# A change to a kernel

A Trainium2 kernel in Tile for eight cores. Each change is traced through the code before it is run; then its result is given, and at the end why.

## The inputs

From the reference program:

~~~python
D_MODEL = 1024
BATCH = 1
SEQ = 1024
DEPTH = 1
PLE_DIM = 256
D_POOL = D_MODEL // 2
POOL_WINDOWS = (2, 4, 8, 16)
N_POOL_GROUPS = len(POOL_WINDOWS)
POOL_GROUP_DIM = D_POOL // N_POOL_GROUPS
SB_HEADS = 8
SB_HEAD_DIM = 64
D_SB = SB_HEADS * SB_HEAD_DIM
Q_BLOCK = 128
D_FF = ((8 * D_MODEL // 3 + 255) // 256) * 256
D_IN = D_POOL + 3 * D_SB + 2 * D_MODEL
RMS_EPS = 1e-6
kernel_name = "hybrid_pool_stickbreaking_gated_block"
_drawn_inputs = setup_float32
def setup_float32(seed: int = 0) -> dict:
    key = jax.random.key(0)
    ks = jax.random.split(key, 20)
    f32 = jnp.float32
    def nrm(k, shape, fan_in):
        return jax.random.normal(k, shape, f32) * (fan_in ** -0.5)
    def gain(k, shape):
        return jnp.ones(shape, f32) + 0.02 * jax.random.normal(k, shape, f32)
    return {
        "x": jax.random.normal(ks[0], (BATCH, SEQ, D_MODEL), f32),
        "p": jax.random.normal(ks[1], (DEPTH, BATCH, SEQ, PLE_DIM), f32),
        "norm_mix": gain(ks[2], (DEPTH, D_MODEL)),
        "w_in": nrm(ks[3], (DEPTH, D_MODEL, D_IN), D_MODEL),
        "w_pool": nrm(ks[4], (DEPTH, N_POOL_GROUPS, POOL_GROUP_DIM, POOL_GROUP_DIM), POOL_GROUP_DIM),
        "pool_scale": gain(ks[5], (DEPTH, D_POOL)),
        "w_branch_a": nrm(ks[6], (DEPTH, D_POOL, D_MODEL), D_POOL),
        "w_branch_b": nrm(ks[7], (DEPTH, D_SB, D_MODEL), D_SB),
        "w_out": nrm(ks[8], (DEPTH, D_MODEL, D_MODEL), D_MODEL),
        "norm_ffn": gain(ks[9], (DEPTH, D_MODEL)),
        "w_ffn_gate": nrm(ks[10], (DEPTH, D_MODEL, D_FF), D_MODEL),
        "w_ffn_up": nrm(ks[11], (DEPTH, D_MODEL, D_FF), D_MODEL),
        "w_ffn_down": nrm(ks[12], (DEPTH, D_FF, D_MODEL), D_FF),
        "norm_ple": gain(ks[13], (DEPTH, D_MODEL)),
        "w_ple_gate": nrm(ks[14], (DEPTH, D_MODEL, D_MODEL), D_MODEL),
        "w_ple_proj": nrm(ks[15], (DEPTH, PLE_DIM, D_MODEL), PLE_DIM),
        "norm_final": gain(ks[16], (D_MODEL,)),
    }
def setup_float32(seed=0):
    import zlib
    import numpy as np
    out = dict(_drawn_inputs(seed))
    spreads = {}
    factors = {'norm_mix': 4.624,
     'pool_scale': 6.54,
     'norm_ffn': 14.136,
     'norm_ple': 200.0,
     'norm_final': 23.438,
     'w_ple_gate': 23.144,
     'p': 8.0,
     'w_ple_proj': 8.0}
    for name, (base, spread) in spreads.items():
        noise = np.random.default_rng([zlib.crc32(name.encode()), seed]).standard_normal(out[name].shape)
        drawn = base * np.exp(spread * noise) if base else spread * noise
        out[name] = __import__('jax').numpy.asarray(drawn.astype(out[name].dtype))
    for name, factor in factors.items():
        out[name] = (out[name] * factor).astype(out[name].dtype)
    return out
def setup_inputs():
    return {k: jnp.asarray(v).astype(jnp.bfloat16) for k, v in setup_float32(0).items()}
~~~

## The kernel

This version passes the check below. Parts that the changes do not touch are left out, as marked.

~~~python
from concourse import mybir
import concourse.bass as bass
from concourse.libnrt import PhysicalAddress, logical_to_physical_core_id
from concourse.replica_groups import get_dma_mask_from_physical
BF = mybir.dt.bfloat16
F16 = mybir.dt.float16
F32 = mybir.dt.float32
AF = mybir.ActivationFunctionType
OP = mybir.AluOpType
GROUPS = [list(range(8))]
CORES = ("core_a", "core_b", "hbm")
WINDOWS = (2, 4, 8, 16)
# ... lines 13 to 18 stand in the diff
    return {
        "p": (None, None, CORES, None),
        "w_ffn_gate": (None, None, "hbm"),
        "w_ffn_up": (None, None, "hbm"),
        "w_ffn_down": (None, "hbm", None),
    }
def rank_phys(arm, r):
    return logical_to_physical_core_id(arm.logical - arm.logical % 8 + r, arm.node_id_4)
def kernel(tc, ins, outs):
    nc = tc.nc
    out = outs[0]
    x_d = ins["x"][0]
    p_d = ins["p"][0, 0]
    rows = lambda name: ins[name][0].rearrange("(k p) n -> p k n", p=128)
    w_in, w_ba, w_bb, w_out = rows("w_in"), rows("w_branch_a"), rows("w_branch_b"), rows("w_out")
    w_fg, w_fu, w_fd = rows("w_ffn_gate"), rows("w_ffn_up"), rows("w_ffn_down")
    w_pg, w_pp = rows("w_ple_gate"), rows("w_ple_proj")
    w_pool = ins["w_pool"][0].rearrange("g c d -> c g d")
    with tc.sbuf_pool(name="wts", bufs=1) as wp, \
         tc.sbuf_pool(name="cst", bufs=1) as cp, \
         tc.sbuf_pool(name="act", bufs=1) as ap, \
         tc.psum_pool(name="ps", bufs=1) as ps:
        def ps_z():
            return ps.tile([128, 1024], F32, name="z", tag="z", bufs=2)
        def ps_mm():
            return ps.tile([128, 512], F32, name="mm", tag="mm", bufs=2)
        def ps_tr():
            return ps.tile([128, 8, 128], BF, name="tr", tag="tr", bufs=1)
        def ps_av():
            return ps.tile([128, 512], F32, name="av", tag="av", bufs=1)
        def w4(shape, name):
            return wp.tile(shape, BF, name=name, tag="w4", bufs=NW)
        sg_a = ap.tile([128, 8, 2, 128], F16, name="sg_a")
        y_a8 = ap.tile([64, 8, 128], F16, name="y_a8")
        h2T = ap.tile([128, 2, 8, 128], F16, name="h2T")
        prcv = ap.tile([128, 1024], F32, name="prcv")
        o_all = ap.tile([128, 4, 8, 256], BF, name="o_all")
        Rt = ap.tile([128, 2, 128], F32, name="Rt")
        gv = cp.tile([32, 128], BF, name="gv")
        gv0 = cp.tile([32, 128], BF, name="gv0")
# ... lines 59 to 61 left out
        pidg = nc.gpsimd.partition_id()
        x_all = [ap.tile([128, 1024], BF, name=f"x{r}", tag="x2k", bufs=8) for r in range(8)]
        wq = w4([128, 8, 3, 64], "wq")
        wgt = w4([128, 8, 2, 128], "wgt")
        for r in range(8):
            nc.sync.dma_start(out=x_all[r][:], in_=x_d[r * 128:(r + 1) * 128, :])
            if r == 0:
                nc.sync.dma_start(out=gv0[0:8, :], in_=ins["norm_mix"].rearrange("o (c p) -> (o c) p", p=128))
            if r == 3:
                for s in range(3):
                    nc.sync.dma_start(out=wq[:, :, s, :], in_=w_in[:, :, bass.ds(pid * 64 + (512 + 512 * s), 64)])
        nc.sync.dma_start(out=gv[0:8, :], in_=ins["norm_mix"].rearrange("o (c p) -> (o c) p", p=128))
        nc.sync.dma_start(out=gv[8:16, :], in_=ins["norm_ffn"].rearrange("o (c p) -> (o c) p", p=128))
        nc.sync.dma_start(out=gv[16:24, :], in_=ins["norm_ple"].rearrange("o (c p) -> (o c) p", p=128))
        nc.sync.dma_start(out=gv[24:28, :], in_=ins["pool_scale"].rearrange("o (c p) -> (o c) p", p=128))
        for s in range(2):
            nc.sync.dma_start(out=wgt[:, :, s, :], in_=w_in[:, :, bass.ds(pid * 128 + (2048 + 1024 * s), 128)])
        wu = [w4([128, 8, 256], f"wu{j}") for j in range(2)]
        for j in range(2):
            nc.sync.dma_start(out=wu[j][:], in_=w_in[:, :, j * 256:(j + 1) * 256])
        wpool = wp.tile([128, 4, 128], BF, name="wpool")
        nc.sync.dma_start(out=wpool[:], in_=w_pool)
        wba = [w4([128, 2, 1024], f"wba{j}") for j in range(2)]
        for j in range(2):
            nc.sync.dma_start(out=wba[j][:], in_=w_ba[:, j * 2:j * 2 + 2])
        wbb = [w4([128, 2, 1024], f"wbb{j}") for j in range(2)]
        for j in range(2):
            nc.sync.dma_start(out=wbb[j][:], in_=w_bb[:, j * 2:j * 2 + 2])
        wo = [w4([128, 2, 1024], f"wo{j}") for j in range(4)]
        for j in range(4):
            nc.sync.dma_start(out=wo[j][:], in_=w_out[:, j * 2:j * 2 + 2])
        x_own = ap.tile([128, 1024], BF, name="x_own", tag="x2k", bufs=8)
        nc.sync.dma_start(out=x_own[:], in_=x_d[bass.ds(pid * 128, 128), :])
        p_sb = ap.tile([128, 256], BF, name="p_sb")
        nc.sync.dma_start(out=p_sb[:], in_=p_d)
        wpp = w4([128, 2, 1024], "wpp")
        nc.sync.dma_start(out=wpp[:], in_=w_pp)
        def gate(load, trigger):
# ... lines 100 to 124 stand in the diff
        nc.vector.memset(flag[:], 0.0)
        nc.vector.memset(flag[:, 0:1], 1.0)
        cw = cp.tile([128, 4, 128], F32, name="cw")
        nc.vector.memset(cw[:], 0.0)
        for g, w in enumerate(WINDOWS):
            for t in range(w - 1):
                nc.vector.memset(cw[:, g, t:t + 1], 1.0 / (t + 1) - 1.0 / w)
        kT = ap.tile([128, 1024], BF, name="kT")
        nc.vector.memset(kT[64:128, :], 0.0)
        qkT = ap.tile([128, 1024], BF, name="qkT")
        vp = ap.tile([128, 8, 128], BF, name="vp")
        nc.vector.memset(vp[:, :, 64:128], 0.0)
        junk = ap.tile([128, 1024], BF, name="junk", tag="junk")
        junkv = ap.tile([128, 1024], BF, name="junkv")
        def rstd_of(ms, n, name):
            r = ap.tile([128, n], F32, name=name)
            nc.gpsimd.tensor_tensor(out=r[:], in0=ms, in1=mhalf[:, 0:n], op=OP.pow)
            return r
        with tc.collective(replica_groups=GROUPS, shared_outs=[sg_a[:], y_a8[:], h2T[:], prcv[:], o_all[:], Rt[:]],
                           sems=8) as cc:
# ... lines 145 to 175 stand in the diff
                for k in range(8):
                    nc.tensor.matmul(mm[:, 0:256], lhsT=wq16[:, k, 0:128], rhs=hT[:, k, t0:t0 + 256],
                                     start=(k == 0), stop=(k == 7), skip_group_check=True)
                for j in range(2):
                    for k in range(8):
                        nc.tensor.matmul(mm[:, 256 + j * 64:320 + j * 64], lhsT=hT[:, k, t0 + j * 128:t0 + (j + 1) * 128],
                                         rhs=wq16[:, k, 128:192], start=False, stop=(k == 7), skip_group_check=True)
# ... lines 183 to 189 stand in the diff
            def attn_z(b):
                n = (b + 1) * 128
                z = ps_z() if b > 3 else ps_mm()
                lhs = qkT[:, b * 128:(b + 1) * 128]
                for c0 in range(0, n, 512):
                    c1 = min(c0 + 512, n)
                    last = c1 == n
                    nc.tensor.matmul(z[:, c0:c1], lhsT=lhs, rhs=kT[:, c0:c1], start=True, stop=not last, skip_group_check=True)
                    if last:
                        nc.tensor.matmul(z[:, n - 128:n], lhsT=idb[:], rhs=negm[:], start=False, stop=True, skip_group_check=True)
                zt[b] = z
            def attn_a(b, cuts=()):
                n = (b + 1) * 128
                z = zt[b]
                f = ap.tile([128, 1024], F32, name="f", tag="f", bufs=2)
                P = ap.tile([128, 1025], F32, name="P", tag="P", bufs=2)
                a = ap.tile([128, 1024], BF, name="a", tag="a", bufs=2)
                nc.gpsimd.memset(P[:, n:n + 1], 1.0)
                hi = n
                for lo in (*cuts, 0):
                    nc.scalar.activation(out=f[:, lo:hi], in_=z[:, lo:hi], func=AF.Sigmoid, scale=-0.125)
                    nc.vector.tensor_tensor_scan(out=P[:, lo:hi][:, ::-1], data0=f[:, lo:hi][:, ::-1], data1=f[:, lo:hi][:, ::-1],
                                                 initial=1.0 if hi == n else P[:, hi:hi + 1], op0=OP.mult, op1=OP.bypass)
                    eng = nc.gpsimd if b in (2, 4, 6) else nc.vector
                    eng.tensor_tensor(out=a[:, lo:hi], in0=P[:, lo + 1:hi + 1], in1=P[:, lo:hi], op=OP.subtract)
                    hi = lo
                at[b] = a
            def attn_y(b, cuts=()):
                if b % 4 == 0:
                    avs[0] = ps_av()
                o = avs[0][:, (b % 4) * 128:(b % 4 + 1) * 128]
                aT = ap.tile([128, 8, 128], BF, name="aT", tag="aT", bufs=2)
                tr = ps_tr()
                hi = b + 1
                for lo in (*[c // 128 for c in cuts], 0):
                    for j in range(lo, hi):
                        nc.tensor.transpose(tr[:, j, :], at[b][:, j * 128:(j + 1) * 128], idb[:])
                    nc.scalar.copy(out=aT[:, lo:hi, :], in_=tr[:, lo:hi, :])
                    for j in range(lo, hi):
                        nc.tensor.matmul(o, lhsT=vp[:, j, :], rhs=aT[:, j, :], start=(hi == b + 1 and j == lo), stop=(lo == 0 and j == hi - 1),
                                         skip_group_check=True)
                    hi = lo
                if b % 4 == 3:
                    nc.scalar.copy(out=y_s[:, b - 3:b + 1, :], in_=avs[0][0:64, :].rearrange("p (r t) -> p r t", r=4))
            def gains():
# ... lines 235 to 262 stand in the diff
            nc.tensor.transpose(gps2[:], gv[:], idb[0:32, 0:32])
            gT2 = cp.tile([128, 32], F32, name="gT2")
            nc.scalar.copy(out=gT2[:], in_=gps2[:])
            nc.scalar.activation(out=gT2[:, 8:16], in_=gps2[:, 8:16], func=AF.Copy, scale=S2)
            nc.scalar.activation(out=gT2[:, 16:24], in_=gps2[:, 16:24], func=AF.Copy, scale=S3)
# ... lines 268 to 288 stand in the diff
                for k in range(8):
                    nc.tensor.matmul(mm[:], lhsT=wg16[:, k, s * 128:(s + 1) * 128], rhs=hT[:, k, 16 + h * 512:528 + h * 512],
                                     start=(k == 0), stop=(k == 7))
                nc.scalar.activation(out=sg_s[:, h * 4:h * 4 + 4, s, :], in_=mm[:].rearrange("p (r t) -> p r t", r=4), func=AF.Sigmoid)
            ue = ap.tile([128, 4, 144], F32, name="ue")
            def pool_u(g2):
                mm = ps_mm()
                for g in range(2):
                    for k in range(8):
                        nc.tensor.matmul(mm[:, g * 144:(g + 1) * 144], lhsT=wu[g2][:, k, g * 128:(g + 1) * 128], rhs=hx[:, k, :],
                                         start=(k == 0), stop=(k == 7))
                nc.scalar.copy(out=ue[:, g2 * 2:g2 * 2 + 2, :], in_=mm[:, 0:288].rearrange("p (g t) -> p g t", g=2))
            poolT = ap.tile([128, 4, 128], F16, name="poolT")
            def pool_sums():
                prev = ue
                for g, w in enumerate(WINDOWS):
                    s = ap.tile([128, 4, 144], F32, name=f"s{w}", tag="s" + str(g % 2), bufs=1)
                    lo, sh = w - 1, w // 2
                    nc.gpsimd.tensor_tensor(out=s[:, g:4, lo:144], in0=prev[:, g:4, lo:144], in1=prev[:, g:4, lo - sh:144 - sh], op=OP.add)
                    nc.gpsimd.tensor_tensor(out=rec[:, g, :], in0=s[:, g, 16:144], in1=rec[:, g, :], op=OP.mult)
                    prev = s
                nc.gpsimd.tensor_tensor(out=poolT[:], in0=rec[:], in1=ue[:, :, 16:144], op=OP.subtract)
            yaT = ap.tile([128, 4, 128], F16, name="yaT")
            def y_a():
                mm = ps_mm()
                for g in range(4):
                    nc.tensor.matmul(mm[:, g * 128:(g + 1) * 128], lhsT=wpool[:, g, :], rhs=poolT[:, g, :], start=True, stop=True)
                for g in range(4):
                    nc.scalar.activation(out=yaT[:, g, :], in_=mm[:, g * 128:(g + 1) * 128], func=AF.Copy, scale=gT2[:, 24 + g:25 + g])
            def branch_a(j):
                mm = ps_mm()
                for c in range(4):
                    for k in range(4):
                        nc.tensor.matmul(mm[:, c * 128:(c + 1) * 128], lhsT=wba[k // 2][:, k % 2, (j * 4 + c) * 128:(j * 4 + c + 1) * 128],
                                         rhs=yaT[:, k, :], start=(k == 0), stop=(k == 3))
                nc.vector.tensor_tensor(out=ma[:, j * 4:j * 4 + 4, :], in0=mm[:].rearrange("p (c t) -> p c t", c=4),
                                        in1=sg_a[:, j * 4:j * 4 + 4, 0, :], op=OP.mult)
            def ple_proj():
                pp = ap.tile([128, 1024], F32, name="pp", tag="P", bufs=2)
                tr = ps_tr()
                for c in range(2):
                    nc.tensor.transpose(tr[:, c, :], p_sb[:, c * 128:(c + 1) * 128], idb[:])
                pT = ap.tile([128, 2, 128], BF, name="pT")
                nc.scalar.copy(out=pT[:], in_=tr[:, 0:2, :])
                for j in range(2):
                    mm = ps_mm()
                    for k in range(2):
# ... lines 336 to 349 stand in the diff
            pool_sums()
            gates(1, 0)
            attn_y(6)
            gates(0, 1)
            attn_y(7, (512,))
            i0 = cc.remote_dma_broadcast_einops(y_a8[:], y_s[:], remote_sem=cc.sems[SEM_Y], rearrange="R p S t -> S p R t")
            y_sent = cc.last_trigger
            cc.wait_inc(cc.sems[SEM_Y], i0, acquire=[y_a8[:]])
            gates(1, 1)
            i0 = cc.remote_dma_broadcast_einops(sg_a[:].rearrange("p r s t -> p r (s t)"), sg_s[:].rearrange("p r s t -> p r (s t)"),
                                                remote_sem=cc.sems[SEM_SG], rearrange="R p S f -> S p R f")
            cc.wait_inc(cc.sems[SEM_SG], i0, acquire=[sg_a[:]])
            y_a()
            ma = ap.tile([128, 8, 128], F32, name="ma", tag="sg_s")
            branch_a(0)
            branch_a(1)
            wfg, wfu, wfd, wpg = [], [], [], []
            late = []
            for j in range(6):
                ncol = 256 if j < 5 else 128
                for lst, src, nm in ((wfg, w_fg, "wfg"), (wfu, w_fu, "wfu")):
                    t = w4([128, 8, 256], f"{nm}{j}")
                    lst.append(t)
                    if j < 3:
                        ld = nc.sync.dma_start(out=t[:, :, 0:ncol], in_=src[:, :, j * 256:j * 256 + ncol])
                        if j == 0:
                            gate(ld, y_sent)
                    else:
                        late.append((t[:, :, 0:ncol], src[:, :, j * 256:j * 256 + ncol]))
            for j in range(6):
                nk = 2 if j < 5 else 1
                t = w4([128, 2, 1024], f"wfd{j}")
                late.append((t[:, 0:nk], w_fd[:, j * 2:j * 2 + nk]))
                wfd.append(t)
            for j in range(4):
                t = w4([128, 2, 1024], f"wpg{j}")
                late.append((t[:], w_pg[:, j * 2:j * 2 + 2]))
                wpg.append(t)
            gfin = cp.tile([128, 1024], BF, name="gfin")
            late.append((gfin[:], ins["norm_final"][:].unsqueeze(0).to_broadcast([128, 1024])))
            ybT = ap.tile([128, 4, 128], F16, name="ybT")
            y_v = y_a8[:].rearrange("p (c b) t -> p b c t", b=2)
            nc.vector.tensor_copy(out=ybT[0:64], in_=y_v[:, 0])
            nc.scalar.copy(out=ybT[64:128], in_=y_v[:, 1])
            mT = ap.tile([128, 8, 128], F16, name="mT", tag="x2k", bufs=8)
            for j in range(2):
                mm = ps_mm()
                for c in range(4):
                    for k in range(4):
                        nc.tensor.matmul(mm[:, c * 128:(c + 1) * 128], lhsT=wbb[k // 2][:, k % 2, (j * 4 + c) * 128:(j * 4 + c + 1) * 128],
                                         rhs=ybT[:, k, :], start=(k == 0), stop=(k == 3))
                mb = ap.tile([128, 4, 128], F32, name="mb", tag="sl", bufs=2)
# ... lines 402 to 438 stand in the diff
                mask = get_dma_mask_from_physical(arm.pa.phys, phys)
# ... lines 440 to 455 stand in the diff
                r = Rt[:].rearrange("p o t -> p (o t)").unsqueeze(1).to_broadcast([128, nch, 256])
                v = lambda t, c0: t[:, c0:c0 + w].rearrange("p (c t) -> p c t", c=nch)
                gs = ap.tile([128, 512], F32, name="gs", tag="sl", bufs=2)
                us = ap.tile([128, 512], F32, name="us", tag="us", bufs=2)
# ... lines 460 to 490 stand in the diff
                pa = PhysicalAddress.from_phys(phys, node_id=arm.node_id_4)
                mask = get_dma_mask_from_physical(arm.pa.phys, phys)
                cc.remote_dma(prcv[:], psend[:], remote_sem=cc.sems[SEM_PART], pid=pa.pnc, routing_id=pa.rid, dma_engine_mask=mask)
                cc.wait_inc(cc.sems[SEM_PART], bin(mask).count("1"), acquire=[prcv[:]])
# ... lines 495 to 531 stand in the diff
            for arm in tc.SwitchCoreId([mybir.EngineType.Pool, mybir.EngineType.SP]):
                r = arm.logical % 8
                if r == 0:
                    nc.sync.dma_start(out=out[0, 0:128, :], in_=o_s[:])
                    n = sum(bin(get_dma_mask_from_physical(rank_phys(arm, q), arm.pa.phys)).count("1") for q in range(1, 8))
                    for h in range(4):
                        sl = slice(h * 256, h * 256 + 256)
                        cc.wait_inc(cc.sems[SEM_O + h], n, acquire=[o_all[:, h, 1:8]])
                        nc.sync.dma_start(out=out[0, 128:1024, sl].rearrange("(r p) f -> p r f", p=128), in_=o_all[:, h, 1:8, :])
                else:
                    phys = rank_phys(arm, 0)
                    pa = PhysicalAddress.from_phys(phys, node_id=arm.node_id_4)
                    for h in range(4):
                        cc.remote_dma(o_all[:, h, r], o_s[:, h * 256:h * 256 + 256], remote_sem=cc.sems[SEM_O + h], pid=pa.pnc,
                                      routing_id=pa.rid, dma_engine_mask=get_dma_mask_from_physical(arm.pa.phys, phys))
~~~

## The check

Each version is built for the chip and then run in the instruction-level simulator with its race detector on. The run must end, and the outputs must be finite and agree with the reference within bounds. A version can fail by a data race, a semaphore race, a deadlock, NaN or inf, wrong values, a read of memory that it has not written, or a refusal by the build. The simulator fills memory that was never written with NaN and refuses most reads of bytes that still belong to an earlier tile. Tile gives a tile its slot at its first write; tiles of one tag take their slots in the order in which the code first writes them, while other ready work may be reordered; a deadlock over slots is found when the kernel is built. The race detector takes semaphore waits and drains, with what follows from them, as order. Queue order serves between TensorE's matmuls and transposes, except in the row-tile case below; on another engine it does not order a compute instruction's write after an earlier compute instruction's read, whatever the distance. It also counts as data races, when nothing orders them, two engines on one PSUM bank and 32-partition quadrant, reads included; two matmuls from different row tiles of one tiling mode into one bank and quadrant; and two Pool instructions in which different Q7 cores both read or both write the same 16 partitions, the cores being counted from each operand's start partition. A wait on an engine's compute instruction covers its earlier compute instructions. Most reads of SBUF or PSUM bytes last written under another tensor's name are refused, padding included.

## Change 1, to the kernel above

~~~diff
--- before.py
+++ after.py
@@ -13,6 +13,8 @@
 NEG = -1.0e30
 EPS = 1e-6
 NW = 16
+DVE_STATS, DVE_EVAC = (1, 3), (0, 2, 4, 6)
+WARM = 10
 SEM_SG, SEM_Y, SEM_H2, SEM_PART, SEM_O = 0, 1, 2, 3, 4
 S2, S3 = 1.0 / 16, 1.0 / 256
 def input_shard_spec():
@@ -100,25 +102,26 @@
             tc.add_manual_dep(load.ins, trigger.ins.name,
                               mybir.DependencyInfo(mybir.DependencyClass.Sync, mybir.DependencyReason.DATA),
                               reason="loads behind the exchange")
+        wz = cp.tile([128, 512], BF, name="wz")
+        nc.vector.memset(wz[:], 0.0)
         warm = cp.tile([128, 1], F32, name="warm")
         nc.vector.memset(warm[:], 0.0)
         nc.scalar.activation(out=warm[:], in_=warm[:], func=AF.Sigmoid)
+        wps = ps.tile([128, 512], F32, name="wps", tag="av", bufs=1)
+        for i in range(WARM):
+            nc.tensor.matmul(wps[:], lhsT=wz[:, 0:128], rhs=wz[:], start=True, stop=True)
         id16 = cp.tile([128, 128], F16, name="id16")
         idb = cp.tile([128, 128], BF, name="idb")
-        id32 = cp.tile([128, 128], F32, name="id32")
-        ones32 = cp.tile([128, 128], F32, name="ones32")
         negm = cp.tile([128, 128], BF, name="negm")
-        mhalf = cp.tile([128, 2], F32, name="mhalf")
+        mhalf = cp.tile([128, 1], F32, name="mhalf")
         nc.vector.memset(mhalf[:], -0.5)
-        nc.vector.memset(idb[:], 0.0)
-        nc.gpsimd.affine_select(out=idb[:], in_=idb[:], pattern=[[-1, 128]], compare_op=OP.not_equal,
-                                fill=1.0, base=0, channel_multiplier=1)
-        nc.vector.tensor_copy(out=id16[:], in_=idb[:])
-        nc.vector.memset(negm[:], 0.0)
+        for t in (id16, idb, negm):
+            nc.vector.memset(t[:], 0.0)
+        for t in (id16, idb):
+            nc.gpsimd.affine_select(out=t[:], in_=t[:], pattern=[[-1, 128]], compare_op=OP.not_equal,
+                                    fill=1.0, base=0, channel_multiplier=1)
         nc.gpsimd.affine_select(out=negm[:], in_=negm[:], pattern=[[-1, 128]], compare_op=OP.is_gt,
                                 fill=NEG, base=0, channel_multiplier=1)
-        nc.vector.tensor_copy(out=id32[:], in_=idb[:])
-        nc.vector.memset(ones32[:], 1.0)
         hT = ap.tile([128, 8, 1040], F16, name="hT", tag="hT")
         nc.vector.memset(hT[:, :, 0:16], 0.0)
         flag = cp.tile([128, 8], F32, name="flag")
@@ -145,31 +148,27 @@
             gT = cp.tile([128, 32], F32, name="gT")
             wq16 = wp.tile([128, 8, 192], F16, name="wq16")
             wg16 = wp.tile([128, 8, 256], F16, name="wg16")
-            def block_h(r2):
-                ms = ap.tile([128, 2], F32, name=f"ms{r2}")
-                for i in range(2):
-                    r = r2 * 2 + i
-                    if i == 0 or r in (3, 7):
-                        nc.scalar.activation(out=junk[:], in_=x_all[r][:], func=AF.Square, scale=1.0 / 32, accum_out=ms[:, i:i + 1])
-                    else:
-                        nc.vector.scalar_tensor_tensor(out=junkv[:], in0=x_all[r][:], scalar=1.0 / 1024, in1=x_all[r][:],
-                                                       op0=OP.mult, op1=OP.mult, accum_out=ms[:, i:i + 1])
-                nc.vector.tensor_scalar(out=ms[:], in0=ms[:], scalar1=EPS, scalar2=None, op0=OP.add)
-                rs = rstd_of(ms[:], 2, f"rs{r2}")
-                for i in range(2):
-                    r = r2 * 2 + i
-                    dg = ap.tile([128, 128], F16, name="dg", tag="dg", bufs=3)
-                    nc.vector.tensor_scalar(out=dg[:], in0=id16[:], scalar1=rs[:, i:i + 1], scalar2=None, op0=OP.mult)
-                    z = ps_z()
-                    for k in range(8):
-                        nc.tensor.matmul(z[:, k * 128:(k + 1) * 128], lhsT=x_all[r][:, k * 128:(k + 1) * 128], rhs=dg[:],
-                                         start=True, stop=True)
-                    dst = hT[:, :, 16 + r * 128:144 + r * 128]
-                    src = z[:].rearrange("p (k t) -> p k t", k=8)
-                    if i == 0:
-                        nc.vector.tensor_copy(out=dst, in_=src)
-                    else:
-                        nc.scalar.copy(out=dst, in_=src)
+            def block_h(r):
+                ms = ap.tile([128, 1], F32, name=f"ms{r}")
+                if r not in DVE_STATS:
+                    nc.scalar.activation(out=junk[:], in_=x_all[r][:], func=AF.Square, scale=1.0 / 32, accum_out=ms[:])
+                else:
+                    nc.vector.scalar_tensor_tensor(out=junkv[:], in0=x_all[r][:], scalar=1.0 / 1024, in1=x_all[r][:],
+                                                   op0=OP.mult, op1=OP.mult, accum_out=ms[:])
+                nc.gpsimd.tensor_scalar(out=ms[:], in0=ms[:], scalar1=EPS, scalar2=1.0, op0=OP.add, op1=OP.mult)
+                rs = rstd_of(ms[:], 1, f"rs{r}")
+                dg = ap.tile([128, 128], F16, name="dg", tag="dg", bufs=3)
+                nc.vector.tensor_scalar(out=dg[:], in0=id16[:], scalar1=rs[:, 0:1], scalar2=None, op0=OP.mult)
+                z = ps_z()
+                for k in range(8):
+                    nc.tensor.matmul(z[:, k * 128:(k + 1) * 128], lhsT=x_all[r][:, k * 128:(k + 1) * 128], rhs=dg[:],
+                                     start=True, stop=True)
+                dst = hT[:, :, 16 + r * 128:144 + r * 128]
+                src = z[:].rearrange("p (k t) -> p k t", k=8)
+                if r in DVE_EVAC:
+                    nc.vector.tensor_copy(out=dst, in_=src)
+                else:
+                    nc.scalar.copy(out=dst, in_=src)
             def block_qkv(b):
                 mm = ps_mm()
                 t0 = 16 + b * 256
@@ -183,7 +182,7 @@
                 sl = slice(b * 256, b * 256 + 256)
                 nc.scalar.copy(out=qkT[:, sl], in_=mm[:, 0:256])
                 nc.scalar.copy(out=kT[0:64, sl], in_=mm[64:128, 0:256])
-                nc.vector.tensor_copy(out=vp[:, b * 2:b * 2 + 2, 0:64], in_=mm[:, 256:384].rearrange("p (a d) -> p a d", a=2))
+                nc.scalar.copy(out=vp[:, b * 2:b * 2 + 2, 0:64], in_=mm[:, 256:384].rearrange("p (a d) -> p a d", a=2))
             y_s = ap.tile([64, 8, 128], F16, name="y_s", tag="x2k", bufs=8)
             avs = {}
             zt, at = {}, {}
@@ -235,28 +234,51 @@
                 gps = ps.tile([128, 32], BF, name="gps", tag="av", bufs=1)
                 nc.tensor.transpose(gps[:], gv0[:], idb[0:32, 0:32])
                 nc.vector.tensor_copy(out=gT[:], in_=gps[:])
+            hx = ap.tile([128, 8, 144], F16, name="hx")
+            g_mix = gT[:, 0:8].unsqueeze(2).to_broadcast([128, 8, 144])
+            def own_h():
+                nc.gpsimd.tensor_tensor(out=hx[:], in0=hT[:, :, bass.ds(pidg * 128, 144)], in1=g_mix, op=OP.mult)
+            rec = ap.tile([128, 4, 128], F32, name="rec")
+            def counts():
+                first = ap.tile([128, 1], F32, name="first")
+                nc.gpsimd.tensor_copy(out=first[:], in_=flag[:, bass.ds(pidg, 1)])
+                for g, w in enumerate(WINDOWS):
+                    nc.gpsimd.tensor_scalar(out=rec[:, g, :], in0=cw[:, g, :], scalar1=first[:, 0:1], scalar2=1.0 / w,
+                                            op0=OP.mult, op1=OP.add)
             gains()
+            counts()
             for k in range(8):
-                nc.vector.tensor_scalar(out=wq16[:, k, :], in0=wq[:, k].rearrange("p s d -> p (s d)"), scalar1=gT[:, k:k + 1],
-                                        scalar2=None, op0=OP.mult)
+                src, g = wq[:, k].rearrange("p s d -> p (s d)"), gT[:, k:k + 1]
+                if k < 5:
+                    nc.vector.tensor_scalar(out=wq16[:, k, :], in0=src, scalar1=g, scalar2=None, op0=OP.mult)
+                else:
+                    nc.scalar.activation(out=wq16[:, k, :], in_=src, func=AF.Copy, scale=g)
             block_h(0)
             block_h(1)
+            block_h(2)
             block_qkv(0)
-            block_h(2)
+            block_h(3)
+            block_h(4)
             block_qkv(1)
             attn_z(0)
             attn_a(0)
             attn_z(1)
             attn_a(1)
-            block_h(3)
+            block_h(5)
+            block_h(6)
             block_qkv(2)
             attn_y(0)
             attn_y(1)
             attn_z(2)
             attn_a(2)
+            block_h(7)
             attn_z(3)
             attn_a(3)
             block_qkv(3)
+            for k in range(8):
+                nc.gpsimd.tensor_scalar(out=wg16[:, k, :], in0=wgt[:, k].rearrange("p s d -> p (s d)"), scalar1=gT[:, k:k + 1],
+                                        scalar2=1.0, op0=OP.mult, op1=OP.mult)
+            own_h()
             attn_z(4)
             attn_a(4)
             gps2 = ps.tile([128, 32], BF, name="gps2", tag="tr", bufs=1)
@@ -268,21 +290,7 @@
             attn_y(2)
             attn_y(3)
             attn_z(5)
-            for k in range(8):
-                nc.vector.tensor_scalar(out=wg16[:, k, :], in0=wgt[:, k].rearrange("p s d -> p (s d)"), scalar1=gT[:, k:k + 1],
-                                        scalar2=None, op0=OP.mult)
             attn_a(5)
-            hx = ap.tile([128, 8, 144], F16, name="hx")
-            g_mix = gT2[:, 0:8].unsqueeze(2).to_broadcast([128, 8, 144])
-            def own_h():
-                nc.gpsimd.tensor_tensor(out=hx[:], in0=hT[:, :, bass.ds(pidg * 128, 144)], in1=g_mix, op=OP.mult)
-            rec = ap.tile([128, 4, 128], F32, name="rec")
-            def counts():
-                first = ap.tile([128, 1], F32, name="first")
-                nc.gpsimd.tensor_copy(out=first[:], in_=flag[:, bass.ds(pidg, 1)])
-                for g, w in enumerate(WINDOWS):
-                    nc.gpsimd.tensor_scalar(out=rec[:, g, :], in0=cw[:, g, :], scalar1=first[:, 0:1], scalar2=1.0 / w,
-                                            op0=OP.mult, op1=OP.add)
             sg_s = ap.tile([128, 8, 2, 128], F16, name="sg_s", tag="sg_s")
             def gates(s, h):
                 mm = ps_mm()
@@ -336,14 +344,12 @@
                         nc.tensor.matmul(mm[:], lhsT=pT[:, k, :], rhs=wpp[:, k, j * 512:(j + 1) * 512], start=(k == 0), stop=(k == 1))
                     nc.scalar.copy(out=pp[:, j * 512:(j + 1) * 512], in_=mm[:])
                 return pp
-            own_h()
-            counts()
-            gates(0, 0)
+            pool_u(0)
+            pool_u(1)
             attn_y(4)
             attn_z(6)
             attn_a(6)
-            pool_u(0)
-            pool_u(1)
+            gates(0, 0)
             attn_y(5)
             attn_z(7)
             attn_a(7, (512,))
@@ -402,37 +408,66 @@
                 nc.vector.tensor_tensor(out=mb[:], in0=mm[:].rearrange("p (c t) -> p c t", c=4),
                                         in1=sg_a[:, j * 4:j * 4 + 4, 1, :], op=OP.mult)
                 nc.vector.tensor_tensor(out=mT[:, j * 4:j * 4 + 4, :], in0=mb[:], in1=ma[:, j * 4:j * 4 + 4, :], op=OP.add)
-            def transposed(src, g0, dst, hf):
-                tr = ps.tile([128, 4, 128], F16, name="tr16", tag=("tr", "av")[hf], bufs=1)
-                for c in range(4):
-                    nc.tensor.transpose(tr[:, c, :], src[:, (hf * 4 + c) * 128:(hf * 4 + c + 1) * 128], id16[:])
-                g = gT2[:, g0 + hf * 4:g0 + hf * 4 + 4].unsqueeze(2).to_broadcast([128, 4, 128])
-                nc.vector.tensor_tensor(out=dst, in0=tr[:], in1=g, op=OP.mult)
-            def rstd2(ss, name):
+            halves = [slice(0, 512), slice(512, 1024)]
+            PIECES = ((0, 512), (512, 768), (768, 1024))
+            pp = ple_proj()
+            x1 = ap.tile([128, 1024], F32, name="x1", tag="f", bufs=2)
+            x1h = ap.tile([128, 1024], F16, name="x1h", tag="x2k", bufs=8)
+            ss2 = ap.tile([128, 3], F32, name="ss2")
+            zs = [ps_mm(), ps_mm(), ps_av()]
+            for kh in range(2):
+                for z, (lo, hi) in zip(zs, PIECES):
+                    for k in range(kh * 4, kh * 4 + 4):
+                        nc.tensor.matmul(z[:, 0:hi - lo], lhsT=mT[:, k, :], rhs=wo[k // 2][:, k % 2, lo:hi], start=(k == 0), stop=False)
+                    if kh:
+                        nc.tensor.matmul(z[:, 0:hi - lo], lhsT=idb[:], rhs=x_own[:, lo:hi], start=False, stop=True)
+            actT = ap.tile([128, 11, 2, 128], BF, name="actT", tag="hT")
+            z01 = [ps_z(), ps_z()]
+            def ffn_own(ks):
+                for k in ks:
+                    for j in range(2):
+                        for s, wt in enumerate((wfg[j], wfu[j])):
+                            for c in range(2):
+                                c0 = s * 512 + c * 256
+                                nc.tensor.matmul(z01[j][:, c0:c0 + 128], lhsT=wt[:, k, c * 128:(c + 1) * 128], rhs=h2T[:, 0, k, :],
+                                                 start=(k == 0 and c == 0), stop=(k == 7), skip_group_check=True)
+            def ffn_mm(z, j, o, first=False):
+                for s, wt in enumerate((wfg[j], wfu[j])):
+                    for c in range(2 if j < 5 else 1):
+                        for k in range(8):
+                            c0 = s * 512 + c * 256 + o * 128
+                            nc.tensor.matmul(z[:, c0:c0 + 128], lhsT=wt[:, k, c * 128:(c + 1) * 128], rhs=h2T[:, o, k, :],
+                                             start=(k == 0 and not first), stop=(k == 7), skip_group_check=True)
+            trt = {}
+            def norm_piece(xh, j, g0, dst):
+                lo, hi = PIECES[j]
+                c0, c1 = lo // 128, hi // 128
+                tr = ps.tile([128, 4, 128], F16, name="tr16", tag="tr" if j != 1 else "av", bufs=1)
+                for c in range(c0, c1):
+                    nc.tensor.transpose(tr[:, c - c0, :], xh[:, c * 128:(c + 1) * 128], id16[:])
+                g = gT2[:, g0 + c0:g0 + c1].unsqueeze(2).to_broadcast([128, c1 - c0, 128])
+                nc.vector.tensor_tensor(out=dst[:, c0:c1, :], in0=tr[:, 0:c1 - c0, :], in1=g, op=OP.mult)
+            for j, (z, (lo, hi)) in enumerate(zip(zs, PIECES)):
+                nc.vector.tensor_copy(out=x1h[:, lo:hi], in_=z[:, 0:hi - lo])
+                nc.scalar.activation(out=junk[:, lo:hi], in_=z[:, 0:hi - lo], func=AF.Square, scale=1.0 / 32, accum_out=ss2[:, j:j + 1])
+                norm_piece(x1h, j, 8, h2T[:, 0])
+                nc.scalar.copy(out=x1[:, lo:hi], in_=z[:, 0:hi - lo])
+                ffn_own(((0, 1, 2), (3, 4, 5), (6, 7))[j])
+            id32 = cp.tile([128, 128], F32, name="id32")
+            nc.gpsimd.tensor_copy(out=id32[:], in_=idb[:])
+            ones32 = cp.tile([128, 128], F32, name="ones32")
+            nc.gpsimd.memset(ones32[:], 1.0)
+            def rstd3(ss, name):
                 t = ap.tile([128, 1], F32, name=name + "_t")
                 nc.vector.tensor_scalar(out=t[:], in0=ss[:, 0:1], scalar1=ss[:, 1:2], scalar2=EPS, op0=OP.add, op1=OP.add)
+                nc.vector.tensor_tensor(out=t[:], in0=t[:], in1=ss[:, 2:3], op=OP.add)
                 return rstd_of(t[:], 1, name + "_r")
-            def square(src, dst):
-                nc.scalar.activation(out=junk[:, 0:512], in_=src, func=AF.Square, scale=1.0 / 32, accum_out=dst)
-            halves = [slice(0, 512), slice(512, 1024)]
-            x1 = ap.tile([128, 1024], F32, name="x1", tag="f", bufs=2)
-            x1h = ap.tile([128, 1024], F16, name="x1h", tag="x2k", bufs=8)
-            ss2 = ap.tile([128, 2], F32, name="ss2")
-            for j, sl in enumerate(halves):
-                z = ps_mm()
-                for k in range(8):
-                    nc.tensor.matmul(z[:], lhsT=mT[:, k, :], rhs=wo[k // 2][:, k % 2, sl], start=(k == 0), stop=False)
-                nc.tensor.matmul(z[:], lhsT=idb[:], rhs=x_own[:, sl], start=False, stop=True)
-                nc.vector.tensor_copy(out=x1h[:, sl], in_=z[:])
-                square(z[:], ss2[:, j:j + 1])
-                transposed(x1h, 8, h2T[:, 0, j * 4:j * 4 + 4, :], j)
-                nc.scalar.copy(out=x1[:, sl], in_=z[:])
-            r2 = rstd2(ss2, "n2")
+            r2 = rstd3(ss2, "n2")
             d2 = ap.tile([128, 128], F32, name="d2")
             nc.vector.tensor_scalar(out=d2[:], in0=id32[:], scalar1=r2[:, 0:1], scalar2=1.0 / S2, op0=OP.mult, op1=OP.mult)
             rp = ps.tile([128, 128], F32, name="rp", tag="tr", bufs=1)
             nc.tensor.matmul(rp[:], lhsT=ones32[:], rhs=d2[:], start=True, stop=True)
-            nc.scalar.copy(out=Rt[:, 0], in_=rp[:])
+            r_out = nc.scalar.copy(out=Rt[:, 0], in_=rp[:])
             for arm in tc.SwitchCoreId([mybir.EngineType.Pool]):
                 phys = rank_phys(arm, (arm.logical % 8) ^ 1)
                 pa = PhysicalAddress.from_phys(phys, node_id=arm.node_id_4)
@@ -440,16 +475,10 @@
                 for buf in (h2T, Rt):
                     cc.remote_dma(buf[:, 1], buf[:, 0], remote_sem=cc.sems[SEM_H2], pid=pa.pnc, routing_id=pa.rid, dma_engine_mask=mask)
                 cc.wait_inc(cc.sems[SEM_H2], 2 * bin(mask).count("1"), acquire=[h2T[:, 1], Rt[:, 1]])
-            pp = ple_proj()
-            actT = ap.tile([128, 11, 2, 128], BF, name="actT", tag="hT")
-            def ffn_mm(z, j, o):
-                for s, wt in enumerate((wfg[j], wfu[j])):
-                    for c in range(2 if j < 5 else 1):
-                        for k in range(8):
-                            c0 = s * 512 + c * 256 + o * 128
-                            mmi = nc.tensor.matmul(z[:, c0:c0 + 128], lhsT=wt[:, k, c * 128:(c + 1) * 128], rhs=h2T[:, o, k, :],
-                                                   start=(k == 0), stop=(k == 7), skip_group_check=True)
-                return mmi
+            for i, (dst, src) in enumerate(late):
+                ld = nc.sync.dma_start(out=dst, in_=src)
+                if i == 0:
+                    gate(ld, r_out)
             def ffn_act(z, j):
                 nch = 2 if j < 5 else 1
                 w = nch * 256
@@ -460,31 +489,23 @@
                 nc.vector.tensor_tensor(out=v(gs, 0), in0=v(z, 0), in1=r, op=OP.mult)
                 nc.scalar.activation(out=gs[:, 0:w], in_=gs[:, 0:w], func=AF.Silu)
                 nc.vector.tensor_tensor(out=v(us, 0), in0=v(z, 512), in1=r, op=OP.mult)
-                nc.gpsimd.tensor_tensor(out=actT[:, j * 2:j * 2 + nch].rearrange("p c o t -> p (c o t)"), in0=us[:, 0:w],
-                                        in1=gs[:, 0:w], op=OP.mult)
-            z01 = [ps_z(), ps_z()]
-            ffn_mm(z01[0], 0, 0)
-            ffn_mm(z01[1], 1, 0)
+                eng = nc.gpsimd if j < 5 else nc.vector
+                eng.tensor_tensor(out=actT[:, j * 2:j * 2 + nch].rearrange("p c o t -> p (c o t)"), in0=us[:, 0:w],
+                                  in1=gs[:, 0:w], op=OP.mult)
             for j in range(6):
                 z = z01[j] if j < 2 else ps_z()
                 if j >= 2:
                     ffn_mm(z, j, 0)
-                mmi = ffn_mm(z, j, 1)
-                if j == 0:
-                    for i, (dst, src) in enumerate(late):
-                        ld = nc.sync.dma_start(out=dst, in_=src)
-                        if i == 0:
-                            gate(ld, mmi)
+                ffn_mm(z, j, 1, first=j < 2)
                 ffn_act(z, j)
             nc.scalar.activation(out=warm[:], in_=actT[:, 10, 0, 0:1], func=AF.Sigmoid)
-            def down(o, sl):
-                z = ps_mm()
+            def down(z, o, lo, hi):
                 for k in range(11):
-                    nc.tensor.matmul(z[:], lhsT=actT[:, k, o, :], rhs=wfd[k // 2][:, k % 2, sl], start=(k == 0), stop=(k == 10))
-                return z
+                    nc.tensor.matmul(z[:, 0:hi - lo], lhsT=actT[:, k, o, :], rhs=wfd[k // 2][:, k % 2, lo:hi], start=(k == 0), stop=(k == 10))
             psend = ap.tile([128, 1024], F32, name="psend", tag="P", bufs=2)
             for j, sl in enumerate(halves):
-                z = down(1, sl)
+                z = ps_mm()
+                down(z, 1, sl.start, sl.stop)
                 (nc.vector.tensor_copy if j else nc.scalar.copy)(out=psend[:, sl], in_=z[:])
             for arm in tc.SwitchCoreId([mybir.EngineType.Pool]):
                 phys = rank_phys(arm, (arm.logical % 8) ^ 1)
@@ -495,37 +516,48 @@
             s12 = ap.tile([128, 1024], F32, name="s12", tag="f", bufs=2)
             x2 = ap.tile([128, 1024], F32, name="x2", tag="f", bufs=2)
             x2h = ap.tile([128, 1024], F16, name="x2h", tag="x2k", bufs=8)
-            ss3 = ap.tile([128, 2], F32, name="ss3")
+            ss3 = ap.tile([128, 3], F32, name="ss3")
             h3T = ap.tile([128, 8, 128], F16, name="h3T")
-            for j, sl in enumerate(halves):
-                z = down(0, sl)
-                nc.vector.tensor_tensor(out=s12[:, sl], in0=prcv[:, sl], in1=x1[:, sl], op=OP.add)
-                nc.vector.tensor_tensor(out=x2h[:, sl], in0=z[:], in1=s12[:, sl], op=OP.add)
-                transposed(x2h, 16, h3T[:, j * 4:j * 4 + 4, :], j)
-                nc.vector.tensor_tensor(out=x2[:, sl], in0=z[:], in1=s12[:, sl], op=OP.add)
-                square(x2[:, sl], ss3[:, j:j + 1])
-            r3 = rstd2(ss3, "n3")
+            zd = [ps_z(), ps_z(), ps_av()]
+            for z, (lo, hi) in zip(zd, PIECES):
+                down(z, 0, lo, hi)
+            zp = [ps_mm(), ps_mm()]
+            def ple_mm(j, ks):
+                lo, hi = PIECES[j]
+                for k in ks:
+                    nc.tensor.matmul(zp[j][:, 0:hi - lo], lhsT=h3T[:, k, :], rhs=wpg[k // 2][:, k % 2, lo:hi], start=(k == 0), stop=(k == 7))
+            nc.vector.tensor_tensor(out=s12[:], in0=prcv[:], in1=x1[:], op=OP.add)
+            for j, (z, (lo, hi)) in enumerate(zip(zd, PIECES)):
+                nc.vector.tensor_tensor(out=x2h[:, lo:hi], in0=z[:, 0:hi - lo], in1=s12[:, lo:hi], op=OP.add)
+                norm_piece(x2h, j, 16, h3T)
+                nc.vector.tensor_tensor(out=x2[:, lo:hi], in0=z[:, 0:hi - lo], in1=s12[:, lo:hi], op=OP.add)
+                nc.scalar.activation(out=junk[:, lo:hi], in_=x2[:, lo:hi], func=AF.Square, scale=1.0 / 32, accum_out=ss3[:, j:j + 1])
+                if j == 0:
+                    ple_mm(0, (0, 1, 2, 3))
+                elif j == 1:
+                    ple_mm(1, (0, 1, 2, 3))
+                    ple_mm(0, (4, 5))
+                else:
+                    zp.append(ps_av())
+                    ple_mm(0, (6, 7))
+                    ple_mm(1, (4, 5, 6, 7))
+                    ple_mm(2, range(8))
+            r3 = rstd3(ss3, "n3")
             r3s = ap.tile([128, 1], F32, name="r3s")
             nc.gpsimd.tensor_scalar(out=r3s[:], in0=r3[:], scalar1=1.0 / S3, scalar2=1.0, op0=OP.mult, op1=OP.mult)
             x3 = ap.tile([128, 1024], F32, name="x3", tag="f", bufs=2)
             x3g = ap.tile([128, 1024], F32, name="x3g", tag="P", bufs=2)
             ss4 = ap.tile([128, 3], F32, name="ss4")
-            for j, (lo, hi) in enumerate(((0, 512), (512, 768), (768, 1024))):
+            for j, (lo, hi) in enumerate(PIECES):
                 sl = slice(lo, hi)
                 w = hi - lo
-                z = ps_mm() if j < 2 else ps_av()
-                for k in range(8):
-                    nc.tensor.matmul(z[:, 0:w], lhsT=h3T[:, k, :], rhs=wpg[k // 2][:, k % 2, sl], start=(k == 0), stop=(k == 7))
                 gt = ap.tile([128, 512], F32, name="gt", tag="sl", bufs=2)
-                nc.scalar.activation(out=gt[:, 0:w], in_=z[:, 0:w], func=AF.Sigmoid, scale=r3s[:, 0:1])
+                nc.scalar.activation(out=gt[:, 0:w], in_=zp[j][:, 0:w], func=AF.Sigmoid, scale=r3s[:, 0:1])
                 nc.vector.tensor_tensor(out=gt[:, 0:w], in0=gt[:, 0:w], in1=pp[:, sl], op=OP.mult)
                 nc.vector.tensor_tensor(out=x3[:, sl], in0=gt[:, 0:w], in1=x2[:, sl], op=OP.add)
                 nc.scalar.activation(out=junk[:, sl], in_=x3[:, sl], func=AF.Square, scale=1.0 / 32, accum_out=ss4[:, j:j + 1])
                 nc.gpsimd.tensor_tensor(out=x3g[:, sl], in0=x3[:, sl], in1=gfin[:, sl], op=OP.mult)
-            t4 = ap.tile([128, 1], F32, name="t4")
-            nc.vector.tensor_scalar(out=t4[:], in0=ss4[:, 0:1], scalar1=ss4[:, 1:2], scalar2=EPS, op0=OP.add, op1=OP.add)
-            nc.vector.tensor_tensor(out=t4[:], in0=t4[:], in1=ss4[:, 2:3], op=OP.add)
-            r4 = rstd_of(t4[:], 1, "n4_r")
+            r4 = rstd3(ss4, "n4")
             o_s = ap.tile([128, 1024], BF, name="o_s", tag="x2k", bufs=8)
             nc.vector.tensor_scalar(out=o_s[:, halves[0]], in0=x3g[:, halves[0]], scalar1=r4[:, 0:1], scalar2=None, op0=OP.mult)
             nc.scalar.activation(out=o_s[:, halves[1]], in_=x3g[:, halves[1]], func=AF.Copy, scale=r4[:, 0:1])
~~~

### Trace

1. The hunks, in order.
   - Constants: `DVE_STATS`, `DVE_EVAC`, `WARM`.
   - Setup: new `wz` (1 KiB) and `wps` (tag `av`), ten warm matmuls, `id16` built on Pool, `mhalf` one column wide, `id32`/`ones32` moved later.
   - `block_h`: one row block per call, `ms`/`rs` [128,1]. The `vp` copy moves to ScalarE.
   - `own_h`, `counts` and `wg16` move earlier and onto Pool; `g_mix` reads `gT`. `wq16` is split between VectorE and ScalarE, and `pool_u` and `gates` are reordered.
   - Middle: `ple_proj` moves earlier, `PIECES` of 512/256/256, `ffn_own`, `norm_piece` (tags `tr`/`av`), `ffn_mm(first=)`. The late loads are gated on `r_out`.
   - End: `down` takes its tile, `zd`, `zp`, `ple_mm`, and `rstd3` for all three norms.

2. Warm block. `wz` is wholly zeroed by `nc.vector.memset(wz[:], 0.0)` before the matmuls read it. `wps` is 512 fp32, one bank, never read, and released after the tenth matmul; `gps` is next in `av` and is written by its transpose before its copy. PSUM banks: `z` 2×2, `mm` 2, `tr` 1, `av` 1, so 8 of 8, with no new tag.

3. Identities and norms. `for t in (id16, idb, negm)` zeroes all three, then the selects fill them. `mhalf[:, 0:n]` is used with n = 1 everywhere, since `block_h` and `rstd3` both pass 1. `id32` and `ones32` are written on Pool before `d2` and `rp` read them.

4. `block_h` order against its readers. `block_qkv(0)` reads columns 16 to 272, blocks 0 and 1; `block_qkv(1)` needs 2 and 3, both called; `block_qkv(2)` needs 4 and 5; `block_qkv(3)` needs 6 and 7. Each is called earlier. Block 7 writes columns 912 to 1040, the end of `hT`. In `wq16`, k = 0..4 goes to VectorE and 5..7 to ScalarE, so all eight are written.

5. Moved Pool work. Does `own_h` read `hT` too early? It follows `block_h(7)`, and its widest window, pidg = 7, covers 896 to 1040. `gT` columns 0:8 come from `gv0`, loaded with `norm_mix`, so the factor equals the former one. Whether `gv0` rows 8 to 31 are filled lies in left-out lines; that read is unchanged. `counts` reads `flag` and `cw`, both set before. Every Pool operand here starts at partition 0, so each Q7 core keeps its own partitions. None is in PSUM.

6. Attention slots. `attn_a(4)` still precedes `attn_y(2)` in code with `a` at two slots. `attn_y(2)` needs nothing of `attn_a(4)`, so it can run ahead and free the slot. `pool_u`, then `gates(0, 0)`, take `mm` slots whose former readers do not depend on them.

7. `zs` = mm, mm, av. For kh = 0, k = 0 starts each bank; for kh = 1 the identity matmul stops it. The three groups are open together but in three banks, so no start clears another's bits.

8. Does `norm_piece(x1h, 1, ...)` deadlock? Its `tr16` takes `av`, whose single slot holds `zs[2]` until the j = 2 lines read it. Those readers are `tensor_copy(out=x1h[:, lo:hi], ...)`, the Square and the `x1` copy. Each needs only the finished `zs[2]` matmuls, none needs `tr16` of j = 1, and their tiles already have slots. They can be scheduled ahead, after which `av` is free. The j = 2 `tr16` uses `tr`, freed by piece 0. The wait is not circular.

9. The same at the end: `zd[2]` is in `av`, and its readers are the j = 2 `x2h` and `x2` adds, needing `s12` and `z` only. `s12` is one full-width add of `prcv` and `x1`; after it `x1` is released, which gives `x2` its `f` slot. `zp.append(ps_av())` comes after the j = 1 `tr16`, whose reader is the VectorE multiply. No cycle.

10. Written bits in `z01`. Gate columns lie in bank 0 (c0 = 0 and 256 for o = 0), up columns in bank 1. At k = 0, c = 0 starts and clears the bank; c = 1 has start False, finds clear bits and overwrites. Could `ffn_mm(z, j, 1, first=j < 2)` accumulate onto stale data? It never starts, and its columns 128 and 384 have not been written since that clear, so k = 0 overwrites and k = 1..7 adds. A start there would have cleared bits only of completed groups. The Trainium skill states this idiom for disjoint columns. For j ≥ 2 the former starts remain, each after the preceding group in its bank is complete.

11. Piece coverage. `ffn_own` takes k 0-2 after piece 0 (chunks 0-3), 3-5 after piece 1 (4-5), 6-7 after piece 2. `ple_mm(0)` sees 0-3, 4-5, 6-7; `ple_mm(1)` 0-3, 4-7; `ple_mm(2)` all eight. Starts fall at k = 0, in separate banks. `ss2`, `ss3` and `ss4` have three columns and `rstd3` adds all three.

12. Late loads. `gate(ld, r_out)` waits on the first `Rt` copy, which needs `x1` and no late weight. Tag `w4`: 13 early tiles, six FFN tiles ungated, then 16 late. The first ten late ones reuse `wu1`, `wba`, `wbb`, `wo` and `wpp`, all read before; the rest follow FFN weights read by the `ffn_mm` loop. `gfin` has its own bytes.

13. Exchange. `h2T[:, 0]` and `Rt[:, 0]` are complete before the send, and `acquire=[h2T[:, 1], Rt[:, 1]]` precedes the o = 1 matmuls. Semaphore counts are untouched.

14. Space, per partition.
   - `wts`: 65536 + 1024 + 3072 + 4096 = 73728.
   - `cst`: `gv` and `gv0` 512, `wz` 1024, `id16`/`idb`/`negm` 768, `cw` 2048, `gT`/`gT2` 256, `gfin` 2048, `id32`/`ones32` 1024, three small ones at 32 B 96; 7776.
   - `act`, shared buffers 31744, `x2k` 16384, `p_sb` 512, `kT` to `junkv` 10240, `hT` 16640, `f` 8192, `P` 2×4128, `a` and `aT` 8192, `dg` 768, `hx` 2304, `rec` 2048, `sg_s` 4096, `ue` 2304, `s0`/`s1` 4608, `poolT`/`yaT`/`pT`/`ybT` 3584, `sl` and `us` 8192, `d2` 512, `h3T` 2048: 130624. Twenty-seven small tiles add 864, giving 131488.
   - The total is 212992, which equals 208 KiB = 212992 with 32-byte padding. It fits with nothing to spare, provided the limit is exactly the 224 − 16 KiB of the Trainium skill's SBUF page, which gives it as approximate. This remains a risk, not a shown overflow.

15. Weighing. No race, cycle, stale read or wrong index was met. The riskiest new access is the start-free o = 1 accumulation in `z01`, closed by `start=(k == 0 and c == 0)` in `ffn_own`, which clears the bank first. The `av` reuse closes on the j = 2 readers' independence. The remaining doubt is the space total. The forecast is that the version will pass, with a build refusal as the likeliest alternative.

Verdict before the run: it passes the check (chance of passing: 70 in 100).

### Result

The version was refused by the build.

~~~text
ValueError: Not enough space for pool "act" with 128.40625 kb per partition, max_allocated=0 in MemoryType.SB. There was 128.25 kb per partition left
Pool allocated at kernel.py:49
~~~

## Trying a fix

The message's 128.40625 kb is 131488 bytes, exactly the `act` sum of step 14. The 128.25 kb left is 131328, so the step's "fits" fails by 160 bytes: outside `act` 160 more than its 73728 + 7776 are taken, or the limit is that much lower; which of the two rests on nothing printed. The change set it off with `wz`, 1024 bytes in `cst`, and with one-column `ms` and `rs` for eight blocks instead of four, eight tiles padded to 32 bytes, 256 in `act`. Without these 1280 there were 1120 to spare. A repair has to supply 160 bytes. `wz` is dead after the ten warm matmuls, whereas tag `us` is first needed in `ffn_act` and has two 2048-byte slots, so `wz` can borrow one.

~~~diff
--- before.py
+++ after.py
@@ -103,5 +103,5 @@
                               mybir.DependencyInfo(mybir.DependencyClass.Sync, mybir.DependencyReason.DATA),
                               reason="loads behind the exchange")
-        wz = cp.tile([128, 512], BF, name="wz")
+        wz = ap.tile([128, 512], BF, name="wz", tag="us", bufs=2)
         nc.vector.memset(wz[:], 0.0)
         warm = cp.tile([128, 1], F32, name="warm")
~~~

`cst` loses 1024 bytes and `act` keeps its size, because `wz` is smaller than a `us` slot: 129.25 kb are left for 128.40625, with 864 bytes over. The first write of `wz` precedes those of `us`, and its only readers, the warm matmuls, wait for nothing that uses `us`. Each `us` writes the columns it reads. The main risk is a fault that the refusal hid, in the `av` reuse or the accumulation in `z01`. Chance of passing: 82 in 100.

The patched version passed the check.

The run confirms that the saving suffices: the build accepts the version, and the check finds no second fault, though the patched version was not run on a chip. The patch cures the shortage and keeps every part of the change. It gives up only the separate bytes of `wz`: the first `us` tile to take that slot now has to wait for the warm matmuls. By the code `junk`, 2048 bytes, could lend its slot as well; no run printed here tries that.

## Why change 1 failed

The message gives the rule: a pool must fit in the bytes that are left when it is allocated. Each tile counts with its padding and each tag with all its slots; the sum of step 14, made in that way, equals the message's figure for `act`. Before the change a free margin of 1120 bytes protected these lines, and 1280 bytes of growth used it up.

On a chip. The build refuses this version, so no program exists and nothing reaches a chip.

The trace in hindsight. Step 14 went wrong in the bytes it took to be left for `act`, not in its sum for `act`. It wrote "It fits with nothing to spare" on the assumption that exactly 208 KiB is usable, a figure that the SBUF page of the Trainium skill gives only as approximate. A total with zero margin against an approximate limit was evidence for refusal.

The growth was also never totalled: step 1 names the 1 KiB of `wz`, but the 256 bytes for the added `ms` and `rs` tiles are nowhere set down as growth. Step 14 names the risk, yet step 15 ranks it below a pass. The patched version passed, so the space was the only fault that the check found.

Step 12 calls the six FFN tiles ungated. The load of `wfg0` has `gate(ld, y_sent)`. It also says that the first `Rt` copy needs `x1`; that copy rests on `ss2`, whose squares are taken straight from `z`. Step 1 says that `own_h` and `counts` move onto Pool, but both were on `nc.gpsimd` before; only `wg16` of the three changed engine. None of this affected the result.

To carry over. When a change adds tiles to pools that already fill SBUF almost wholly, add up the growth, padding included. Treat a total that only equals an approximate limit as a likely refusal.
